# A change to a kernel

A Trainium2 kernel in raw Bass. Each change is traced through the code before it is run; then its result is given, and at the end why.

## The inputs

From the reference program:

~~~python
D_MODEL = 1024
BATCH = 1
SEQ = 1024
DEPTH = 1
DEC_BATCH = 8
DEC_SEQ = 4
PAST_LEN = 1024
PAGE_SIZE = 128
D_MIX = D_MODEL
MLA_HEADS = 8
QK_NOPE_DIM = 64
QK_ROPE_DIM = 32
QK_HEAD_DIM = QK_NOPE_DIM + QK_ROPE_DIM
V_HEAD_DIM = 64
Q_LORA_RANK = 256
KV_LORA_RANK = 128
MLA_WIDTH = MLA_HEADS * V_HEAD_DIM
RET_HEADS = 8
RET_DK = 64
RET_DV = 64
RET_WIDTH = RET_HEADS * RET_DV
RET_CHUNK = 128
ROPE_THETA = 10000.0
QUERY_BLOCK = 128
IN_SIZES = (Q_LORA_RANK, KV_LORA_RANK, QK_ROPE_DIM, RET_HEADS * RET_DK, RET_HEADS * RET_DK, RET_HEADS * RET_DV, RET_WIDTH)
D_IN = sum(IN_SIZES)
PEER_KEYS = 128
PEER_EXPERTS = PEER_KEYS * PEER_KEYS
PEER_HEADS = 8
PEER_QDIM = 256
PEER_TOPK = 16
PEER_BLOCK = 256
EPS = 1e-6
kernel_name = "hymba_mla_retnet_peer_step"
_drawn_inputs = setup_inputs
def setup_inputs(seed: int = 0) -> dict:
    key = jax.random.key(seed)
    ks = jax.random.split(key, 24)
    n_pages = PAST_LEN // PAGE_SIZE
    n_used = DEC_BATCH * n_pages
    n_pool = n_used + n_used // 4
    def nrm(k, shape, scale):
        return jax.random.normal(k, shape, jnp.float32) * scale
    def gain(k, shape):
        return 1.0 + 0.02 * jax.random.normal(k, shape, jnp.float32)
    page_table = jax.random.permutation(ks[0], n_pool)[:n_used].reshape(DEC_BATCH, n_pages).astype(jnp.int32)
    return {
        'x_prompt': nrm(ks[1], (BATCH, SEQ, D_MODEL), 1.0),
        'x_sample': nrm(ks[2], (DEC_BATCH, DEC_SEQ, D_MODEL), 1.0),
        'cache_kv_latent': nrm(ks[3], (DEPTH, n_pool, PAGE_SIZE, KV_LORA_RANK), 1.0),
        'cache_k_rope': nrm(ks[4], (DEPTH, n_pool, PAGE_SIZE, QK_ROPE_DIM), 1.0),
        'state_ret': nrm(ks[5], (DEPTH, DEC_BATCH, RET_HEADS, RET_DK, RET_DV), 0.5),
        'page_table': page_table,
        'attn_norm_w': gain(ks[6], (DEPTH, D_MODEL)),
        'w_in': nrm(ks[7], (DEPTH, D_MODEL, D_IN), D_MODEL ** -0.5),
        'q_a_norm_w': gain(ks[8], (DEPTH, Q_LORA_RANK)),
        'w_uq': nrm(ks[9], (DEPTH, Q_LORA_RANK, MLA_HEADS * QK_HEAD_DIM), Q_LORA_RANK ** -0.5),
        'q_norm_w': gain(ks[10], (DEPTH, QK_HEAD_DIM)),
        'kv_a_norm_w': gain(ks[11], (DEPTH, KV_LORA_RANK)),
        'w_ukv': nrm(ks[12], (DEPTH, KV_LORA_RANK, MLA_HEADS * (QK_NOPE_DIM + V_HEAD_DIM)), KV_LORA_RANK ** -0.5),
        'k_norm_w': gain(ks[13], (DEPTH, QK_HEAD_DIM)),
        'ret_norm_w': gain(ks[14], (DEPTH, RET_WIDTH)),
        'w_o': nrm(ks[15], (DEPTH, D_MIX, D_MODEL), D_MIX ** -0.5),
        'ffn_norm_w': gain(ks[16], (DEPTH, D_MODEL)),
        'w_peer_q': nrm(ks[17], (DEPTH, D_MODEL, PEER_HEADS * PEER_QDIM), D_MODEL ** -0.5),
        'peer_sub_keys1': nrm(ks[18], (DEPTH, PEER_KEYS, PEER_QDIM // 2), (PEER_QDIM // 2) ** -0.5),
        'peer_sub_keys2': nrm(ks[19], (DEPTH, PEER_KEYS, PEER_QDIM // 2), (PEER_QDIM // 2) ** -0.5),
        'peer_u': nrm(ks[20], (DEPTH, PEER_EXPERTS, D_MODEL), D_MODEL ** -0.5),
        'peer_v': nrm(ks[21], (DEPTH, PEER_EXPERTS, D_MODEL), 0.3),
    }
def setup_inputs(seed=0):
    import zlib
    import numpy as np
    out = dict(_drawn_inputs(seed))
    spreads = {}
    factors = {'q_a_norm_w': 8.0,
     'q_norm_w': 7.205,
     'k_norm_w': 8.0,
     'ret_norm_w': 3.692,
     'ffn_norm_w': 2.708}
    for name, (base, spread) in spreads.items():
        noise = np.random.default_rng([zlib.crc32(name.encode()), seed]).standard_normal(out[name].shape)
        drawn = base * np.exp(spread * noise) if base else spread * noise
        out[name] = __import__('jax').numpy.asarray(drawn.astype(out[name].dtype))
    for name, factor in factors.items():
        out[name] = (out[name] * factor).astype(out[name].dtype)
    return out
~~~

## The kernel

This version passes the check below. Parts that the changes do not touch are left out, as marked.

~~~python
from contextlib import ExitStack
import concourse.bass as bass
from concourse import mybir
ALU = mybir.AluOpType
ACT = mybir.ActivationFunctionType
F32 = mybir.dt.float32
I32 = mybir.dt.int32
U32 = mybir.dt.uint32
AX_X = mybir.AxisListType.X
P = 128
D = 1024
DC = D // P
TILES = 8
ST = 32
SEQS, STEPS = 8, 4
PAGES = 8
H = 8
NOPE, ROPE = 64, 32
QK = NOPE + ROPE
QR, KVR = 256, 128
LAT = QR + KVR + ROPE
K = 16
SLOTS = H * K
GROUPS, GS = 4, 32
U_RING, V_RING = 8, 9
PIECE = 256
N_IN, N_LAT, N_O, N_PQ = 10, 2, 4, 8
O_0 = N_IN + N_LAT
PQ_0 = O_0 + N_O
PIECES = PQ_0 + N_PQ
S_TILE = 1
B_TILES = (2, 3)
EPS = 1e-6
SCALE = QK ** -0.5
LOWEST = -3.0e38
class Steps:
    def __init__(self, eng, sem):
        self.eng, self.sem, self.n, self.last = eng, sem, 0, None
    def done(self, instruction):
        instruction.then_inc(self.sem, 1)
        self.n += 1
        self.last = (self.sem, self.n)
    def raises(self, instruction, sem, value):
        instruction.then_inc(sem, 1)
        self.last = (sem, value)
    def wait(self, behind=0):
        if self.last is None:
            return
        sem, value = self.last
        if behind:
            assert sem is self.sem
            if value > behind:
                self.eng.wait_ge(sem, value - behind)
        else:
            self.eng.wait_ge(sem, value)
    def close(self):
        self.wait()
# ... lines 58 to 61 left out
def piece_order():
    order = []
# ... lines 64 to 85 stand in the diff
                        attn_w, weights, qa_w, q_w, kva_w, w_ukT, k_w, ret_w,
                        ffn_w, keys1T, keys2T, up_rows, down_rows,
# ... lines 88 to 92 left out
    with ExitStack() as ctx:
        mix_rows = nc.dram_tensor("mix_rows", (ST, D), F32).ap()
        def sb(name, shape, dt=F32):
            return ctx.enter_context(nc.sbuf_tensor(name, shape, dt))
        def sem(name):
            return ctx.enter_context(nc.semaphore(name))
        ps = ctx.enter_context(nc.psum_tensor("ps", [P, 8, 512], F32))
        acc = ps[:, 0:2, :]
        def bank(i, n=P, w=512):
            return ps[0:n, 2 + i, 0:w]
        ident = sb("ident", [P, P])
        attn_wc = sb("attn_wc", [P, DC])
# ... lines 105 to 116 left out
        resid = sb("resid", [P, D])
        rope_t = sb("rope_t", [P, 192])
        table = sb("table", [P, D])
        wbuf = sb("wbuf", [P, 2, DC, PIECE])
        xT = sb("xT", [P, DC, P])
        mix = sb("mix", [P, D])
        ss = sb("ss", [P, 4])
        lat = sb("lat", [P, LAT])
# ... lines 125 to 129 left out
        rq = qT[:, 0:4, :].rearrange("p h q -> p (h q)")
        rk = qT[:, 4:8, :].rearrange("p h q -> p (h q)")
        rv = sb("rv", [P, 512])
        th = sb("th", [P, 512])
        R = sb("R", [P, 4, 64])
        root_x = sb("root_x", [P, 16])
# ... lines 136 to 153 left out
        junk = arena[:, 3072:4096]
# ... lines 155 to 198 left out
        spare_k = kT[:, :, 512:1024]
        spare_v = vN[:, 4:8, :].rearrange("p t c -> p (t c)")
        def of_s(t, one, other):
            return one if t == TILES else other
        QT = spare_v[:, 0:256].rearrange("p (b h s) -> p b h s", b=SEQS, h=H)
        QPC = spare_v[:, 256:512]
# ... lines 205 to 214 left out
        x_s = spare_v[0:ST, 1024:2048]
        Rs = spare_k[:, 0:4, :].rearrange("p r (b v) -> p r b v", b=SEQS)
        wkT = spare_k[:, 4, :].rearrange("p (r l) -> p r l", r=4)
        rope_s = spare_k[:, 5, 0:192]
        cross_s = spare_k[:, 5, 192:256].rearrange("p (h b) -> p h b", h=H)
        same_s = spare_k[:, 5, 256:264]
        dec_state_s = spare_k[:, 5, 264:268]
# ... lines 222 to 227 stand in the diff
        osq_s = x_s[:, 512:1024]
        qflat = qT[:, :, :].rearrange("p h q -> p (h q)")
# ... lines 230 to 235 left out
        kpT = rv[:, :].rearrange("p (b c) -> p b c", b=2)
        kp, kpt = th[:, 0:256], th[:, 256:512]
        rpages = xT[:, 0:4].rearrange("p c q -> p (c q)").rearrange("p (j c) -> p j c", j=PAGES)
        cnew = xT[0:STEPS, 4:8]
        QPT = h_cur[:, :].rearrange("p (q b h s) -> p q b h s", q=4, b=SEQS, h=H)
# ... lines 241 to 257 left out
        piece_done = sem("piece_done")
        vec = sem("vector_steps")
        act_s = sem("scalar_steps")
        squares = sem("squares")
        wide_ready = sem("wide_ready")
        turned = sem("turned")
        xT_a = sem("xT_a")
        xT_b = sem("xT_b")
# ... lines 266 to 269 left out
        th_ready = sem("th_ready")
        rg_ready = sem("rg_ready")
        rotated = sem("rotated")
# ... lines 273 to 318 left out
        y_stored = sem("y_stored")
        R_stored = sem("R_stored")
# ... lines 321 to 326 stand in the diff
        s_pages_in = sem("s_pages_in")
        raw_taken = sem("raw_taken")
# ... lines 329 to 367 left out
        PROJECT = [3, 3, 3, 3, 3, 5]
        QKV = [3, 2, 3, 3, 2, 2]
# ... lines 370 to 376 stand in the diff
        PEER = [[2, 2], [2, 2], [2, 1], [2, 2], [2, 2], [1, 2], [2, 2], [1, 2], [2, 2]]
        TURN_OVER = 4
        def sites():
            bounds = []
            for t in range(TILES + 1):
                at = (t - 1) * SLOTS + sum(sum(two) for two in PEER[TURN_OVER:])
                if t < TILES:
                    sizes = FRONTS[t]
# ... lines 385 to 387 left out
                for n in sizes + before + after:
                    at += n
                    bounds.append(max(at, 0))
            assert at == SLOTS * TILES + GS, at
# ... lines 392 to 407 left out
        def _(sp):
            def load_tile(t):
                if t:
                    sp.wait_ge(h_moved, t)
                    sp.wait_ge(wide_ready, wide_no(t - 1, 2))
                if t == TILES:
                    sp.dma_start(resid[0:ST], x_sample).then_inc(tile_in, 16)
                    sp.wait_ge(s_mix_out, 16 * 2)
                    sp.dma_start(mix[0:ST], mix_rows).then_inc(s_mix_in, 16)
                    return
                sp.dma_start(resid[:], x_prompt[t * P:(t + 1) * P, :]).then_inc(tile_in, 16)
                sp.dma_start(rope_t[:], rope_rows[t * P:(t + 1) * P, :]).then_inc(tile_in, 16)
                sp.dma_start(table[:], decay_in).then_inc(tile_in, 16)
            def load_piece(t, w):
                at = PIECE_AT[t, w]
                if at >= 2:
                    sp.wait_ge(piece_done, at - 1)
                n = {N_IN: 2 * 768, N_IN + 1: 2 * 512}.get(w, DC * PIECE)
                sp.dma_start(piece_of(t, w)[:, 0:n], weights[w][:, 0:n]).then_inc(w_in_buf[at % 2], 16)
            def store_latents(t, latent, pe, n):
                sp.wait_ge(lat_ready, in_order(t) + 1)
                sp.dma_start(latent, latn[0:n, QR:QR + KVR]).then_inc(lat_stored, 16)
                sp.dma_start(pe, lat[0:n, QR + KVR:LAT]).then_inc(lat_stored, 16)
            def load_mask(t):
                sp.wait_ge(inner_ready, in_order(t) + 1)
                sp.dma_start(table[:, 0:(t + 1) * P], mask_rows[:, (TILES - 1 - t) * P:TILES * P]).then_inc(mask_in, 16)
# ... lines 434 to 448 stand in the diff
                load_piece(t, O_0)
                if t == B_TILES[0]:
                    load_piece(t, O_0 + 1)
# ... lines 452 to 454 left out
                if t != B_TILES[0]:
                    load_piece(t, O_0 + 1)
                if t == S_TILE:
# ... lines 458 to 462 left out
                    sp.wait_ge(s_mla_taken, 1)
                    sp.dma_start(mix_rows[:, 0:512], mla_s).then_inc(s_mix_out, 16)
# ... lines 465 to 470 stand in the diff
                        load_pages(B_TILES.index(t + 1), w - PQ_0 - 2)
            def store_y(t):
# ... lines 473 to 480 left out
            def page_no(b, j):
                return sp.value_load(ptab[0:1, b * PAGES + j:b * PAGES + j + 1], min_val=0, max_val=cache_latent.shape[0] - 1)
# ... lines 483 to 501 left out
            def load_sample(i):
                if i == 0:
                    for dst, src in ((x_s, x_sample), (rope_s[0:ST], rope_rows[TILES * P:TILES * P + ST, :]), (wkT, w_ukT),
                                     (cross_s[0:ST], s_decay_cross), (same_s[0:ST], s_same),
                                     (dec_state_s, s_decay_state), (dec_k_s[0:ST], s_decay_k),
                                     (dec_in_s[0:ST], s_decay_in), (mask4, mask_new)):
                        sp.dma_start(dst, src).then_inc(s_const_in, 16)
                else:
                    for b in range(SEQS):
                        sp.dma_start(Rs[:, i - 1, b, :], state[b, 2 * i - 2:2 * i].rearrange("h k v -> (h k) v")).then_inc(s_state_in, 16)
            def load_pages_tables(i):
                sp.wait_ge(scores_ready, H * B_TILES[i] + 5)
                sp.dma_start(rpages, rope_pages).then_inc(s_pages_in, 16)
                sp.wait_ge(lat_stored, 32 * (S_TILE + 2))
# ... lines 516 to 518 left out
            def store_states():
# ... lines 520 to 524 left out
                sp.dma_start(mix_rows[:, 512:1024], th[0:ST]).then_inc(s_mix_out, 16)
            load_tile(0)
            for dst, src in ((ident, eye), (attn_wc, attn_w)):
                sp.dma_start(dst[:], src).then_inc(first_in, 16)
            for w in range(2):
                load_piece(0, w)
            for dst, src in ((kva_wb, kva_w.partition_broadcast(P)), (qa_wc, qa_w),
# ... lines 532 to 535 left out
                sp.dma_start(dst[:], src).then_inc(const_in, 16)
# ... lines 537 to 551 left out
        def _(pool):
# ... lines 553 to 564 left out
            def v_rows(t, g, j):
# ... lines 566 to 568 left out
                at = g * GS + (j if t == TILES else (j % 4) * 8 + j // 4)
# ... lines 570 to 586 left out
        def _(pe):
# ... lines 588 to 595 left out
            def v_round(t, g, r):
# ... lines 597 to 601 left out
                for half in range(2):
                    for c in range(4):
                        v = t * SLOTS + g * GS + 4 * r + c
                        at = (4 * r + c if t == TILES else 8 * c + r) * GS
                        if half == 0:
                            pe.wait_ge(v_in[v % V_RING], 16 * (v // V_RING + 1))
                        mm = pe.matmul(acc[32 * c:32 * c + 32, half, :], (Zs if t == TILES else Z)[:, at:at + GS],
                                       v_ring[:, v % V_RING, half * 512:(half + 1) * 512], start=False, stop=last)
# ... lines 610 to 617 stand in the diff
                    mm = pe.transpose(ps[:, 2 + c // 4, (c % 4) * P:(c % 4) * P + n],
                                      src[0:n, c * P:(c + 1) * P], ident[0:n, 0:n])
                mm.then_inc(turned, 1)
# ... lines 621 to 641 stand in the diff
                        slots()
                    if w == 5:
                        latents(t, n)
            def project(t, w, n):
                cols = LAT - PIECE if w == 1 else PIECE
                piece(t, w, ps[0:n, 2 + IN_BANK[w], (w % 2) * PIECE:(w % 2) * PIECE + cols], n, cols)
            def latents(t, n):
                pe.wait_ge(lat_ready, in_order(t) + 1)
                for c in range(3):
                    mm = pe.transpose(ps[:, 3, c * P:c * P + n], latn[0:n, c * P:(c + 1) * P], ident[0:n, 0:n])
                mm.then_inc(latT_ps, 1)
            def weights_landed(t, w):
# ... lines 654 to 659 stand in the diff
                for g, b in ((0, 2), (1, 1)):
                    for c in range(2):
                        mm = pe.matmul(bank(b, n, 384), latT[:, c, 0:n], uq[:, c, g * 384:(g + 1) * 384],
                                       start=(c == 0), stop=(c == 1))
                mm.then_inc(piece_done, 1)
            def heads_turn(t):
                pe.wait_ge(qk_ready, t + 1)
                pe.wait_ge(inner_ready, in_order(t) + 1)
                pe.wait_ge(R_ready, t + 2)
                for h in range(H):
                    mm = pe.transpose(ps[0:QK, 2 + (0, 5)[h // 4], (h % 4) * P:(h % 4 + 1) * P], qbuf[:, h, :], ident[:])
                mm.then_inc(qT_ps, 1)
                for h in range(H):
                    mm = pe.transpose(ps[0:QK, 2 + (3, 4)[h // 4], (h % 4) * P:(h % 4 + 1) * P], kbuf[:, h, :], ident[:])
# ... lines 674 to 679 left out
            def retention_inner(t, n):
                pe.wait_ge(rT_ready, in_order(t) + 1)
# ... lines 682 to 687 left out
            def retention_out(t, n):
                pe.wait_ge(inner_ready, in_order(t) + 1)
# ... lines 690 to 693 left out
            def qkv_and_retention(t, slots):
                queries(t, P)
                weights_landed(t, N_IN + 1)
                pe.wait_ge(rotated, in_order(t) + 1)
# ... lines 698 to 700 left out
                mm.then_inc(kv_ps if t in B_TILES else piece_done, 1)
                slots()
                pe.wait_ge(rg_ready, in_order(t) + 1)
# ... lines 704 to 725 left out
            def attention(t, s):
                if s < H:
                    if s == 0:
                        pe.wait_ge(o_taken, in_order(t) + 1)
# ... lines 730 to 767 left out
            def peer(t, s, n, slots):
# ... lines 769 to 771 left out
                for j in range(2):
                    if s < H:
# ... lines 774 to 778 left out
                        if j == 1:
                            mm.then_inc(piece_done, 1)
# ... lines 781 to 825 left out
            def page_scores(b, frees_piece):
# ... lines 827 to 831 left out
                for j in range(PAGES + 1):
# ... lines 833 to 837 left out
                    if frees_piece and j == 0:
                        mm.then_inc(piece_done, 1)
                    mm = pe.matmul(ps[0:n, 5, j * 32:(j + 1) * 32], k, qr.rearrange("p h s -> p (h s)"), start=False, stop=True)
                mm.then_inc(sT_ps, 1)
            def batch_softmax(i, slots):
# ... lines 843 to 846 left out
                pe.transpose(ps[:, 5, 304:304 + STEPS], sT[0:STEPS, PAGES].rearrange("p b c -> p (b c)"),
                             ident[0:STEPS, 0:STEPS]).then_inc(s_ps, 1)
# ... lines 849 to 852 left out
                pe.transpose(ps[0:STEPS, 5, 0:P], prob[:, 1024:1028], ident[:]).then_inc(s_pT_ps, 1)
# ... lines 854 to 866 left out
                pe.transpose(ps[:, 5, 2 * P:3 * P], ol[:, :], ident[:]).then_inc(s_oT_ps, 1)
            def sample_batch(i, slots):
# ... lines 869 to 871 left out
                pe.wait_ge(wide_ready, wide_no(t, 1))
# ... lines 873 to 883 left out
                if i == 1:
# ... lines 885 to 887 left out
                    mm.then_inc(piece_done, 1)
                    pe.wait_ge(s_mla_taken, 1)
# ... lines 890 to 896 stand in the diff
                pe.wait_ge(s_q_ready, 1)
                for r in range(4):
                    pe.transpose(ps[:, 2, r * 32:(r + 1) * 32], mix_s[0:n, r * P:(r + 1) * P], ident[0:n, 0:n])
                for h in range(H):
                    pe.transpose(ps[:, 3, h * 32:(h + 1) * 32], qp4[0:n, h * P:(h + 1) * P], ident[0:n, 0:n])
                pe.transpose(ps[0:64, 4, 0:32], kp2n[0:n, :], ident[0:n, 0:n]).then_inc(s_q_ps, 1)
# ... lines 903 to 927 left out
                for h in range(H):
# ... lines 929 to 932 left out
                    if h == 0:
                        pe.wait_ge(inner_ready, in_order(t) + 1)
# ... lines 935 to 938 left out
                pe.wait_ge(o_taken, in_order(t) + 1)
# ... lines 940 to 966 left out
        def _(act):
            own = Steps(act, act_s)
            def gelu(t, g):
                act.wait_ge(dot_done, t * SLOTS + (g + 1) * GS)
                at = slice(g * GS, (g + 1) * GS)
                act.activation(gelus[:, at], dots[:, at], ACT.Gelu).then_inc(gelu_done, 1)
# ... lines 973 to 987 left out
            def put_y(t):
# ... lines 989 to 991 left out
                own.wait()
# ... lines 993 to 1001 left out
            def turned_copy(t, j, n, scale):
                act.wait_ge(turned, turn_no(t, j))
                own.wait()
                if scale is None:
                    src = bank(1).rearrange("p (c q) -> p c q", c=4)[:, :, 0:n]
                    own.raises(act.activation(xT[:, 4:8, 0:n], src, ACT.Copy), xT_b, turn_no(t, j))
                else:
                    for c in range(4):
                        ins = act.activation(xT[:, 4 + c, 0:n], bank(1, P, c * P + n)[:, c * P:], ACT.Copy, scale=scale[:, 4 + c:5 + c])
                        if c < 3:
                            own.done(ins)
                    own.raises(ins, xT_b, turn_no(t, j))
            def square_sum(src, n, width, at, wide=junk):
                own.wait()
                out = wide if width == D else junk_lat
                return act.activation(out[0:n, 0:width], src, ACT.Square, accum_out=ss[0:n, at:at + 1])
            def norm_in(t, n):
                if t == TILES:
                    act.wait_ge(s_const_in, 16 * 9)
                else:
# ... lines 1022 to 1045 stand in the diff
                own.done(act.activation(sqq[0:n, 0:384], bank(2, n, 384), ACT.Square))
                return act.activation(sqq[0:n, 384:768], bank(1, n, 384), ACT.Square)
            def qkv(t):
                own.done(q_squares(t, P))
                if t in B_TILES:
                    act.wait_ge(kv_ps, B_TILES.index(t) + 1)
                else:
                    act.wait_ge(piece_done, PIECE_AT[t, N_IN + 1] + 1)
                own.raises(act.activation(sqk, bank(3), ACT.Square), squares, square_no(t, 3))
                for g, b in ((0, 2), (1, 1)):
                    own.done(act.activation(qbuf[:, 4 * g:4 * g + 4], bank(b, P, 384).rearrange("p (h d) -> p h d", h=4), ACT.Copy))
                own.raises(act.activation(kbuf[:, :, 0:NOPE], bank(3).rearrange("p (h d) -> p h d", h=H), ACT.Copy), raw_ready, t + 1)
                own.raises(act.activation(vN[:, t, :], bank(4), ACT.Copy), v_ready, t + 1)
# ... lines 1059 to 1064 left out
            def retention(t, n, banks):
                act.wait_ge(rT_ps, in_order(t) + 1)
                own.wait()
                rqT_, rkT_ = of_s(t, (rqT_s, rkT_s), (rqT, rkT))
                if t == TILES:
                    act.wait_ge(acc_set, S_TILE)
# ... lines 1071 to 1073 left out
            def attention(t, s):
                if s < H:
                    act.wait_ge(scores_ready, H * t + s + 1)
                    w = (t + 1) * P
                    own.raises(act.activation(scores[:, s % 2, 0:w], scores[:, s % 2, 0:w], ACT.Exp, bias=nb[:, s:s + 1],
                                              scale=SCALE, accum_out=sums[:, s:s + 1]), prob_ready, H * t + s + 1)
# ... lines 1080 to 1091 left out
            def h_squares(t, n):
# ... lines 1093 to 1096 left out
                own.wait()
                own.raises(act.activation(h_cur[0:n], resid[0:n], ACT.Copy), h_moved, t + 1)
            def peer(t, s, n):
                if s < H:
                    act.wait_ge(piece_done, PIECE_AT[t, PQ_0 + s] + 1)
# ... lines 1102 to 1104 left out
                    dst = pq[:, s % 2, :].rearrange("p (j q) -> p j q", j=2)[:, :, 0:n]
                    own.raises(act.activation(dst, src, ACT.Copy), pq_ready, H * t + s + 1)
            def copy_keys(t, s, n):
                if s >= 1:
# ... lines 1109 to 1112 left out
                    own.raises(act.activation(sS[0:n, h % 2], ps[0:n, 6 + h % 2, 0:256].rearrange("p (j k) -> p j k", j=2), ACT.Copy),
                               keys_copied, H * t + h + 1)
            def gate_exps(t, n):
                act.wait_ge(gate_in, t + 1)
                own.raises(act.activation(gate_x[0:n], gate_x[0:n], ACT.Exp), gate_exp, t + 1)
            def out_and_peer(t, n, slots, following):
# ... lines 1119 to 1125 left out
                turned_copy(t, 2, n, None)
                slots()
# ... lines 1128 to 1133 stand in the diff
                    slots()
            def project(t, n, slots):
# ... lines 1136 to 1141 stand in the diff
                        gate_exps(t - 1, P)
                    if w % 2 == 1:
                        slots()
                values_and_gates(t, n)
            def prompt_front(t, slots):
                project(t, P, slots)
# ... lines 1148 to 1150 left out
                retention(t, P, (5, 0))
                slots()
# ... lines 1153 to 1160 stand in the diff
                    slots()
                if t == S_TILE:
# ... lines 1163 to 1168 left out
            def pages_turned(b):
# ... lines 1170 to 1172 left out
                own.wait()
# ... lines 1174 to 1187 left out
            def scores_copied(b):
                act.wait_ge(sT_ps, b + 1)
                c = b % BATCH
                own.wait()
                own.done(act.activation(sT[:, 0:PAGES, c, :], ps[:, 5, 0:256].rearrange("p (j c) -> p j c", j=PAGES), ACT.Copy))
                own.raises(act.activation(sT[0:STEPS, PAGES, c, :], ps[0:STEPS, 5, 256:288], ACT.Copy), sT_copied, b + 1)
            def batch_softmax(i, slots):
                slots()
                act.wait_ge(s_max, i + 1)
                own.wait()
# ... lines 1198 to 1206 left out
            def sample_batch(i, slots):
# ... lines 1208 to 1217 left out
                    scores_copied(b)
                batch_softmax(i, slots)
# ... lines 1220 to 1226 stand in the diff
                slots()
                retention(t, n, (3, 4))
# ... lines 1229 to 1232 left out
            def sample_rest(slots):
# ... lines 1234 to 1237 left out
                own.wait()
                own.done(act.activation(xn[:, 0, 0:512], bank(0), ACT.Copy))
                own.raises(act.activation(xn[:, 0, 512:1024], bank(1), ACT.Copy), xn_spread, 1)
# ... lines 1241 to 1252 left out
        def _(dve):
            own = Steps(dve, vec)
            def do(instruction_of, *args, behind=0, **kwargs):
                own.wait(behind)
                own.done(instruction_of(*args, **kwargs))
            def do_signal(sem_, value, instruction_of, *args, behind=0, **kwargs):
                own.wait(behind)
                own.raises(instruction_of(*args, **kwargs), sem_, value)
# ... lines 1261 to 1268 left out
            def make_coefs(t, g):
                at = slice(g * GS, (g + 1) * GS)
# ... lines 1271 to 1288 left out
            def hand_numbers(t, g):
                if t >= 2 and g == 0:
                    dve.wait_ge(v_done, SLOTS * (t - 1))
                at = slice(g * GS, (g + 1) * GS)
                do_signal(handed, group_no(t, g) + 1, dve.transpose, codesT[:, t % 2, at], codes[:, t % 2, at])
            def hand_sample():
                t = TILES
                do_signal(sample_f, 1, dve.tensor_copy, mix[0:ST, 0:P], codes[0:ST, 0])
# ... lines 1297 to 1303 left out
            def turned_copy(t, j, n, scale):
                dve.wait_ge(turned, turn_no(t, j))
                src, dst = bank(0).rearrange("p (c q) -> p c q", c=4)[:, :, 0:n], xT[:, 0:4, 0:n]
                if scale is None:
                    do_signal(xT_a, turn_no(t, j), dve.tensor_copy, dst, src)
                else:
# ... lines 1310 to 1316 stand in the diff
                else:
                    do_signal(wide_ready, wide_no(t, 0), dve.tensor_scalar, mix[0:n], resid[0:n], root_y[0:n, 0:1], None, ALU.mult)
            def rotate(dst, src, cos, sin, tmp, shape, signal=None):
                half = shape[-1] // 2
                do(dve.tensor_tensor, tmp, src, cos, ALU.mult)
                do(dve.tensor_tensor, dst[:, :, 0:half], src[:, :, half:], sin[:, :, 0:half], ALU.mult, behind=1)
                do(dve.tensor_tensor, dst[:, :, half:], src[:, :, 0:half], sin[:, :, half:], ALU.mult, behind=2)
                if signal:
                    do_signal(*signal, dve.tensor_tensor, dst, dst, tmp, ALU.add)
                else:
                    do(dve.tensor_tensor, dst, dst, tmp, ALU.add)
            def heads(ap, d=64):
                return ap.rearrange("p (h d) -> p h d", d=d)
# ... lines 1330 to 1338 stand in the diff
                do(dve.tensor_scalar, root_x[0:n, 0:1], ss[0:n, 1:2], 1.0 / QR, EPS, ALU.mult, ALU.add)
                do(dve.tensor_scalar, root_x[0:n, 1:2], ss[0:n, 2:3], 1.0 / KVR, EPS, ALU.mult, ALU.add)
                root(n, 2)
                if t:
                    dve.wait_ge(lat_stored, 32 * in_order(t))
                do(dve.tensor_scalar, latn[0:n, 0:QR], lat[0:n, 0:QR], root_y[0:n, 0:1], None, ALU.mult)
                do_signal(lat_ready, in_order(t) + 1, dve.scalar_tensor_tensor, out=latn[0:n, QR:], in0=lat[0:n, QR:QR + KVR],
                          scalar=root_y[0:n, 1:2], in1=kva_wb[0:n], op0=ALU.mult, op1=ALU.mult)
            def latents_turned(t, n):
                dve.wait_ge(latT_ps, in_order(t) + 1)
                src = ps[:, 3, 0:384].rearrange("p (c q) -> p c q", c=3)
                do(dve.tensor_tensor, latT[:, 0:2, 0:n], src[:, 0:2, 0:n], over(qa_wc[:], 2, [P, 2, n]), ALU.mult)
                do_signal(latT_ready, in_order(t) + 1, dve.tensor_copy, of_s(t, latTn, latT[:, 2])[:, 0:n], src[:, 2, 0:n])
            def norm_queries(n, from_psum):
                rows = rope_s if from_psum else rope_t
# ... lines 1354 to 1362 left out
            def rotated_key(dst, n):
                rows = rope_s if n == ST else rope_t
# ... lines 1365 to 1367 left out
            def qkv(t, slots):
                do_signal(kd_ready, t + 1, dve.tensor_tensor, heads(kd), heads(rk[:]), over(dec_k[:], 2, [P, H, 64]), ALU.mult)
                slots()
                dve.wait_ge(squares, square_no(t, 3))
# ... lines 1372 to 1408 left out
            def retention_decay(t):
                dve.wait_ge(inner_ps, in_order(t) + 1)
# ... lines 1411 to 1419 left out
            def retention_sum(t):
                dve.wait_ge(o_ps, in_order(t) + 1)
                do_signal(o_taken, in_order(t) + 1, dve.tensor_tensor, oret, bank(1), oret, ALU.add)
            def attention(t, s):
                if s == 0:
                    dve.wait_ge(mask_in, 16 * (t + 1))
                if s < H:
                    dve.wait_ge(scores_ps, H * t + s + 1)
                    own.wait()
# ... lines 1429 to 1445 left out
            def out(t, n, slots):
                if t == TILES:
                    dve.wait_ge(tile_in, 48 * TILES + 16)
                dve.wait_ge(piece_done, PIECE_AT[t, O_0 + 1] + 1)
                do(dve.tensor_tensor, resid[0:n, 0:512], resid[0:n, 0:512], bank(2, n), ALU.add)
                slots()
                dve.wait_ge(piece_done, PIECE_AT[t, O_0 + 3] + 1)
                do_signal(h_ready, t + 1, dve.tensor_tensor, resid[0:n, 512:], resid[0:n, 512:], bank(3, n), ALU.add)
            def norm_ffn(t, n):
                dve.wait_ge(squares, square_no(t, 4))
# ... lines 1456 to 1491 left out
            def gate_logits(t, n):
# ... lines 1493 to 1497 left out
                do(dve.tensor_tensor, gates[0:n, t % 2].rearrange("p (h k) -> p h k", h=H), gate_x[0:n],
                   over(ms8[0:n, 0:8], 2, [n, H, K]), ALU.mult)
            HEADS_HERE = 6
            def out_and_peer(t, n, slots, following):
# ... lines 1502 to 1510 left out
                here = HEADS_HERE if following else H
# ... lines 1512 to 1517 stand in the diff
                        slots()
# ... lines 1519 to 1527 stand in the diff
                    do(dve.tensor_scalar, ret_wb[:], ret_wb[:], 0.5, None, ALU.mult)
                slots()
                latents(t, n)
                slots()
                head_before(6)
                slots()
                head_before(7)
                slots()
                latents_turned(t, n)
                slots()
                if 0 < t < TILES:
                    gate_logits(t - 1, P)
# ... lines 1540 to 1547 stand in the diff
                qkv(t, slots)
# ... lines 1549 to 1556 left out
                slots()
                for s in range(H + 2):
# ... lines 1559 to 1566 stand in the diff
                if t in B_TILES:
                    sample_batch(B_TILES.index(t), slots)
# ... lines 1569 to 1571 left out
            def sample_queries(slots):
                t, n = TILES, ST
                do(dve.tensor_tensor, heads(kd[0:n]), heads(rk[0:n]), over(dec_k_s[0:n], 2, [n, H, 64]), ALU.mult)
                dve.wait_ge(squares, square_no(t, 3))
                do(dve.tensor_reduce, ms8[0:n, 0:8], heads(sqq[0:n], QK), AX_X, ALU.add)
                do(dve.tensor_scalar, root_x[0:n, 0:8], ms8[0:n, 0:8], 1.0 / QK, EPS, ALU.mult, ALU.add)
                root(n, 8)
                norm_queries(n, True)
                do(dve.tensor_tensor, heads(mix_s[0:n, 0:512]), qbuf[0:n, :, 0:NOPE], over(k_wb[0:n, 0:NOPE], 1, [n, H, NOPE]), ALU.mult)
# ... lines 1581 to 1585 left out
                dve.wait_ge(acc_set, S_TILE)
# ... lines 1587 to 1593 left out
                for a in range(2):
                    src = bank(2 + a, P, 128).rearrange("p (r b s) -> p b r s", r=4, b=SEQS)
                    dst = QT.rearrange("p b (r a) s -> p a b r s", a=2)[:, a]
# ... lines 1597 to 1600 left out
            def sample_retention(slots):
                t, n = TILES, ST
                dve.wait_ge(inner_ps, in_order(t) + 1)
                for g, b in ((0, 0), (1, 5)):
                    src = heads(bank(b, n), P)[:, :, 0:n]
                    dmat = half(dec_in_s[0:n].rearrange("p (h i) -> p h i", h=H), g)
                    own.wait()
# ... lines 1608 to 1634 left out
                dve.wait_ge(o_ps, in_order(t) + 1)
# ... lines 1636 to 1697 left out
            def sample_batch(i, slots):
# ... lines 1699 to 1704 left out
                for q in range(4):
                    of = slice(32 * q, 32 * q + 32)
                    dst, src = QPT[of, q], QPC[of].rearrange("p (b h s) -> p b h s", b=SEQS, h=H)
# ... lines 1708 to 1722 left out
                if i == 1:
                    dve.wait_ge(piece_done, PIECE_AT[t, N_IN + 1] + 1)
                    do_signal(s_mla_taken, 1, dve.tensor_copy, mla_s, bank(0, ST))
                slots()
# ... lines 1727 to 1733 stand in the diff
                slots()
            def sample_rest(slots):
# ... lines 1736 to 1741 left out
            norm_in(0, P)
# ... lines 1743 to 1835 left out
        args.append(nc.dram_tensor(name, a.shape, mybir.dt.from_np(a.dtype), kind="ExternalInput").ap())
    for name, shape in outs.items():
        args.append(nc.dram_tensor(name, shape, F32, kind="ExternalOutput").ap())
# ... lines 1839 to 1844 left out
~~~

## The check

Each version is built for the chip and then run in the instruction-level simulator with its race detector on. The run must end, and the outputs must be finite and agree with the reference within bounds. A version can fail by a data race, a semaphore race, a deadlock, NaN or inf, wrong values, a read of memory that it has not written, or a refusal by the build. The simulator fills memory that was never written with NaN and refuses most reads of bytes that still belong to an earlier tile.

## Change 1, to the kernel above

~~~diff
--- before.py
+++ after.py
@@ -64,22 +64,20 @@
     for t in range(TILES):
         order += [(t, w) for w in range(O_0)]
         if t == S_TILE:
-            order += [(TILES, w) for w in range(O_0 - 1)]
+            order += [(TILES, N_IN)]
         order += [(t, w) for w in range(O_0, PIECES)]
     return order + [(TILES, w) for w in range(O_0, PIECES)]
 PIECE_AT = {tw: i for i, tw in enumerate(piece_order())}
 def in_order(t):
     return S_TILE + 1 if t == TILES else t + (t > S_TILE)
 def turn_no(t, j):
-    if t == TILES:
-        return 3 * S_TILE + 2 if j == 0 else 3 * TILES + j + 1
-    return 3 * t + j + 1 + ((t, j) > (S_TILE, 0))
+    return 3 * t + j + 1 - (t == TILES)
 def wide_no(t, j):
     return 3 * t + j + 1 - 2 * (t == TILES)
 def square_no(t, j):
     if t == TILES:
-        return 4 * S_TILE + 3 + j if j < 4 else 4 * TILES + 4
-    return 4 * t + j + 3 * ((t, j) > (S_TILE, 3))
+        return 4 * TILES + 4 if j == 4 else 4 * S_TILE + (2 if j == 1 else 3 + j)
+    return 4 * t + j + ((t, j) > (S_TILE, 1)) + 2 * ((t, j) > (S_TILE, 3))
 def over(ap, axis, shape):
     return ap.unsqueeze(axis).to_broadcast(shape)
 def hybrid_decoder_step(nc, x_prompt, x_sample, cache_latent, cache_rope, state, page_table,
@@ -222,6 +220,13 @@
         dec_k_s = spare_k[:, 5, 268:276]
         dec_in_s = spare_k[:, 6, 0:256]
         xn_s = xn[:, S_TILE % 2]
+        xT_s = spare_k[:, 7, 0:256].rearrange("p (c t) -> p c t", c=DC)
+        q_lat_s, kv_lat_s = spare_k[0:ST, 6, 256:512], spare_k[0:ST, 7, 256:256 + LAT - QR]
+        rq_s, rk_s = x_s[:, 0:512], x_s[:, 512:1024]
+        rv_s, rg_s = xn_s[0:ST, 0:512], xn_s[0:ST, 512:1024]
+        S_PIECES = [q_lat_s, kv_lat_s] + [a[:, i * PIECE:(i + 1) * PIECE] for a in (rq_s, rk_s, rv_s, rg_s) for i in range(2)]
+        def s_piece_bank(w):
+            return ps[0:ST, 2 + (0 if w < 8 else 2), (w % 2) * PIECE:(w % 2) * PIECE + S_PIECES[w].shape[1]]
         qp4 = xn[:, S_TILE % 2]
         mix_s = xT[:, :, :].rearrange("p c q -> p (c q)")
         crossv_s = x_s[:, 0:512]
@@ -321,6 +326,9 @@
         kv_ps = sem("kv_ps")
         s_const_in = sem("s_const_in")
         s_x_ready = sem("s_x_ready")
+        s_turned = sem("s_turned")
+        s_xT = sem("s_xT")
+        s_proj_taken = sem("s_proj_taken")
         s_mla_taken = sem("s_mla_taken")
         s_mix_out = sem("s_mix_out")
         s_mix_in = sem("s_mix_in")
@@ -370,7 +378,7 @@
         ATTEND = [4] * H + [5, 5]
         OUT = [4, 4, 4, 2, 2, 2]
         FRONTS = {t: PROJECT + QKV + ATTEND + OUT for t in range(TILES)}
-        FRONTS[1] = [3, 2, 3, 2, 3, 3] + [2] * 6 + [1] * H + [2, 2] + [3, 3, 4, 3, 4, 4, 4, 4, 4, 3, 3, 2, 3] + [2, 2, 2, 2, 1, 2]
+        FRONTS[1] = [3, 4, 4, 4, 4, 4] + [2] * 6 + [1] * H + [2, 2] + [4, 3, 4, 3, 4, 4, 4, 4, 3, 4] + [2, 2, 2, 2, 1, 2]
         FRONTS[2] = [3, 2, 3, 2, 3, 3] + [2] * 6 + [1, 2, 1, 1, 2, 1, 1, 1, 1, 1] + [3] + [3, 3, 2] * BATCH + [3, 2, 2, 2] + [2, 2, 2, 2, 1, 2]
         FRONTS[3] = [3, 2, 3, 2, 3, 3] + [2] * 6 + [1, 2, 1, 2, 1, 2, 1, 1, 2, 1] + [2] + [3, 3, 2] * BATCH + [3, 2, 2, 1] + [2, 2, 2, 2, 1, 2]
         LAST = [9, 9, 5, 3, 3, 3] + [3, 3] * H + [2, 2] + [58]
@@ -434,15 +442,14 @@
             def front(t):
                 for w in range(0 if t else 2, O_0):
                     load_piece(t, w)
-                    if t == S_TILE and 2 <= w < 7:
-                        load_sample(w - 2)
+                    if t == S_TILE and 2 <= w < 6:
+                        load_sample(w - 1)
                 if t >= 2:
                     store_y(t - 2)
                 store_latents(t, lat_prompt[t * P:(t + 1) * P, :], pe_prompt[t * P:(t + 1) * P, :], P)
                 load_mask(t)
                 if t == S_TILE:
-                    for w in range(O_0 - 1):
-                        load_piece(TILES, w)
+                    load_piece(TILES, N_IN)
                     store_latents(TILES, lat_sample, pe_sample, ST)
                 if t in B_TILES:
                     load_pages_tables(B_TILES.index(t))
@@ -465,6 +472,8 @@
                 for w in range(O_0 + 2, PQ_0 + 2):
                     load_piece(t, w)
                 load_tile(t + 1)
+                if t + 1 == S_TILE:
+                    load_sample(0)
                 for w in range(PQ_0 + 2, PIECES):
                     load_piece(t, w)
                     if t + 1 in B_TILES:
@@ -610,8 +619,8 @@
                         if half == 1:
                             mm.then_inc(v_done, 1)
             def turn(t, j, src, n):
-                if t == TILES and j < 2:
-                    pe.wait_ge(*((s_x_ready, 1), (s_mix_in, 16))[j])
+                if t == TILES and j == 1:
+                    pe.wait_ge(s_mix_in, 16)
                 else:
                     pe.wait_ge(wide_ready, wide_no(t, j))
                 for c in range(DC):
@@ -621,21 +630,43 @@
             def xT_copied(t, j):
                 pe.wait_ge(xT_a, turn_no(t, j))
                 pe.wait_ge(xT_b, turn_no(t, j))
+            def turn_sample():
+                pe.wait_ge(s_x_ready, 1)
+                for c in range(DC):
+                    mm = pe.transpose(ps[:, 5, c * ST:(c + 1) * ST], xn_s[0:ST, c * P:(c + 1) * P], ident[0:ST, 0:ST])
+                mm.then_inc(s_turned, 1)
+            def sample_piece(w):
+                if w == 0:
+                    pe.wait_ge(s_xT, 1)
+                if w >= 2:
+                    pe.wait_ge(s_proj_taken, w - 1)
+                cols = S_PIECES[w].shape[1]
+                for c in range(DC):
+                    mm = pe.matmul(s_piece_bank(w), xT_s[:, c], wbuf[:, PIECE_AT[S_TILE, w] % 2, c, 0:cols],
+                                   start=(c == 0), stop=(c == DC - 1))
+                mm.then_inc(piece_done, 1)
             def piece(t, w, out, n, cols=PIECE):
                 if w in (0, O_0):
                     xT_copied(t, 0 if w == 0 else 1)
                 weights_landed(t, w)
                 for c in range(DC):
                     mm = pe.matmul(out, xT[:, c, 0:n], wbuf[:, PIECE_AT[t, w] % 2, c, 0:cols], start=(c == 0), stop=(c == DC - 1))
-                mm.then_inc(piece_done, 1)
+                if t == S_TILE and w < N_IN:
+                    sample_piece(w)
+                else:
+                    mm.then_inc(piece_done, 1)
             IN_BANK = (2, 2, 3, 3, 4, 4, 5, 5, 0, 0)
             def project_all(t, n, slots):
-                turn(t, 0, of_s(t, xn_s, mix), n)
+                turn(t, 0, mix, n)
+                if t == S_TILE:
+                    turn_sample()
                 slots()
                 for w in range(N_IN):
-                    if t == TILES and w == 4:
-                        pe.wait_ge(wide_ready, wide_no(S_TILE, 1))
-                    if 0 < t < TILES and w == 4:
+                    if t == S_TILE and w == 2:
+                        pe.wait_ge(s_xT, 1)
+                    if t == S_TILE and w == 8:
+                        pe.wait_ge(s_proj_taken, 8)
+                    if t and w == 4:
                         pe.wait_ge(keys_copied, H * t)
                     project(t, w, n)
                     if w % 2 == 1:
@@ -654,6 +685,8 @@
                 at = PIECE_AT[t, w]
                 pe.wait_ge(w_in_buf[at % 2], 16 * (at // 2 + 1))
             def queries(t, n):
+                if t == S_TILE:
+                    pe.wait_ge(s_proj_taken, N_IN)
                 pe.wait_ge(latT_ready, in_order(t) + 1)
                 weights_landed(t, N_IN)
                 uq = uq_of(t)
@@ -890,7 +923,10 @@
                 slots()
             def sample_mixer(slots):
                 t, n = TILES, ST
-                project_all(t, n, slots)
+                pe.wait_ge(wide_ready, wide_no(S_TILE, 1))
+                latents(t, n)
+                for _ in range(3):
+                    slots()
                 queries(t, n)
                 slots()
                 pe.wait_ge(rg_ready, in_order(t) + 1)
@@ -1022,24 +1058,35 @@
                     act.wait_ge(tile_in, 48 * (t + 1))
                     if t >= 3:
                         act.wait_ge(y_stored, 16 * (t - 2))
-                own.raises(square_sum(of_s(t, x_s, resid)[0:n, :], n, D, 0, of_s(t, xn_s, junk)), squares, square_no(t, 1))
+                own.raises(square_sum(of_s(t, x_s, resid)[0:n, :], n, D, of_s(t, 1, 0), of_s(t, xn_s, junk)), squares, square_no(t, 1))
             def lat_squares(t, n):
-                act.wait_ge(piece_done, PIECE_AT[t, 1] + 1)
+                if t < TILES:
+                    act.wait_ge(piece_done, PIECE_AT[t, 1] + 1)
                 if t:
                     act.wait_ge(lat_stored, 32 * in_order(t))
                 own.wait()
-                own.done(act.activation(lat[0:n, :], bank(2, n, LAT), ACT.Copy))
+                if t < TILES:
+                    own.done(act.activation(lat[0:n, :], bank(2, n, LAT), ACT.Copy))
+                else:
+                    own.done(act.activation(lat[0:n, 0:QR], q_lat_s, ACT.Copy))
+                    own.done(act.activation(lat[0:n, QR:LAT], kv_lat_s, ACT.Copy))
                 own.done(square_sum(lat[0:n, 0:QR], n, QR, 1))
                 own.done(square_sum(lat[0:n, QR:QR + KVR], n, KVR, 2))
                 own.raises(square_sum(lat[0:n, QR + KVR:LAT], n, ROPE, 3), squares, square_no(t, 2))
             def values_and_gates(t, n):
-                act.wait_ge(piece_done, PIECE_AT[t, 7] + 1)
+                if t < TILES:
+                    act.wait_ge(piece_done, PIECE_AT[t, 7] + 1)
                 own.wait()
-                own.done(act.activation(rv[0:n, :], bank(5, n), ACT.Copy))
-                act.wait_ge(piece_done, PIECE_AT[t, 9] + 1)
+                own.done(act.activation(rv[0:n, :], of_s(t, rv_s, bank(5, n)), ACT.Copy))
+                if t < TILES:
+                    act.wait_ge(piece_done, PIECE_AT[t, 9] + 1)
                 if t == S_TILE + 1:
                     act.wait_ge(s_mix_out, 16)
-                own.raises(act.activation(th[0:n, :], bank(0, n), ACT.Tanh, scale=0.5), th_ready, in_order(t) + 1)
+                own.raises(act.activation(th[0:n, :], of_s(t, rg_s, bank(0, n)), ACT.Tanh, scale=0.5), th_ready, in_order(t) + 1)
+            def take_sample_piece(w):
+                act.wait_ge(piece_done, PIECE_AT[S_TILE, w] + 1)
+                own.wait()
+                own.raises(act.activation(S_PIECES[w], s_piece_bank(w), ACT.Copy), s_proj_taken, w + 1)
             def q_squares(t, n):
                 act.wait_ge(piece_done, PIECE_AT[t, N_IN] + 1)
                 own.wait()
@@ -1128,6 +1175,8 @@
                 for s in range(H + 1):
                     if s == 4 and following:
                         norm_in(t + 1, following)
+                        if t + 1 == S_TILE:
+                            norm_in(TILES, ST)
                     copy_keys(t, s, n)
                     slots()
                     peer(t, s, n)
@@ -1136,6 +1185,8 @@
                 turned_copy(t, 0, n, attn_wc)
                 slots()
                 for w in range(N_IN):
+                    if t == S_TILE:
+                        take_sample_piece(w)
                     if w == 1:
                         lat_squares(t, n)
                     if w == N_IN - 1 and 0 < t < TILES:
@@ -1153,8 +1204,6 @@
                 slots()
                 slots()
                 heads_turned(t)
-                if t == S_TILE:
-                    norm_in(TILES, ST)
                 slots()
                 for s in range(H + 2):
                     attention(t, s)
@@ -1220,7 +1269,10 @@
                 slots()
             def sample_mixer(slots):
                 t, n = TILES, ST
-                project(t, n, slots)
+                lat_squares(t, n)
+                values_and_gates(t, n)
+                for _ in range(3):
+                    slots()
                 own.raises(q_squares(t, n), squares, square_no(t, 3))
                 slots()
                 slots()
@@ -1310,7 +1362,8 @@
                     do_signal(xT_a, turn_no(t, j), dve.tensor_tensor, dst, src, over(scale[:, 0:4], 2, [P, 4, n]), ALU.mult)
             def norm_in(t, n):
                 dve.wait_ge(squares, square_no(t, 1))
-                do(dve.tensor_scalar, root_x[0:n, 0:1], ss[0:n, 0:1], 1.0 / D, EPS, ALU.mult, ALU.add)
+                at = of_s(t, 1, 0)
+                do(dve.tensor_scalar, root_x[0:n, 0:1], ss[0:n, at:at + 1], 1.0 / D, EPS, ALU.mult, ALU.add)
                 root(n, 1)
                 if t == TILES:
                     do_signal(s_x_ready, 1, dve.tensor_scalar, xn_s[0:n], x_s[0:n], root_y[0:n, 0:1], None, ALU.mult)
@@ -1330,9 +1383,10 @@
             def half(ap, a):
                 return ap.rearrange("p (r a) d -> p a r d", a=2)[:, a]
             def rotate_retention(t, n, w, b, dst, signal=None):
-                dve.wait_ge(piece_done, PIECE_AT[t, w - 1] + 1)
+                if t < TILES:
+                    dve.wait_ge(piece_done, PIECE_AT[t, w - 1] + 1)
                 rows = of_s(t, rope_s, rope_t)
-                rotate(heads(dst[0:n]), heads(bank(b, n)), over(rows[0:n, 64:128], 1, [n, H, 64]),
+                rotate(heads(dst[0:n]), heads(of_s(t, (rq_s, rk_s)[b - 3], bank(b, n))), over(rows[0:n, 64:128], 1, [n, H, 64]),
                        over(rows[0:n, 128:192], 1, [n, H, 64]), heads(ropet[0:n]), [n, H, 64], signal)
             def latents(t, n):
                 dve.wait_ge(squares, square_no(t, 2))
@@ -1512,6 +1566,8 @@
                 for s in range(H + 1):
                     if s == HEADS_HERE and following:
                         norm_in(t + 1, following)
+                        if t + 1 == S_TILE:
+                            norm_in(TILES, ST)
                     if 1 <= s <= here:
                         peer(t, s - 1, n, slots)
                     else:
@@ -1519,9 +1575,13 @@
                     slots()
             def project(t, n, slots):
                 def head_before(h):
-                    if 0 < t < TILES:
+                    if t:
                         peer(t - 1, h, P, lambda: None)
                 turned_copy(t, 0, n, attn_wc)
+                if t == S_TILE:
+                    dve.wait_ge(s_turned, 1)
+                    do_signal(s_xT, 1, dve.tensor_tensor, xT_s, ps[:, 5, 0:DC * ST].rearrange("p (c t) -> p c t", c=DC),
+                              over(attn_wc[:], 2, [P, DC, ST]), ALU.mult)
                 if t == 0:
                     dve.wait_ge(const_in, 16 * N_CONST)
                     dve.wait_ge(const_set, 2)
@@ -1540,8 +1600,10 @@
                 slots()
                 rotate_retention(t, n, 4, 3, rq)
                 rotate_retention(t, n, 6, 4, rk, (rotated, in_order(t) + 1))
+                gate(t, n)
+            def gate(t, n):
                 dve.wait_ge(th_ready, in_order(t) + 1)
-                do_signal(rg_ready, in_order(t) + 1, dve.scalar_tensor_tensor, out=th[0:n], in0=th[0:n], scalar=1.0, in1=bank(0, n),
+                do_signal(rg_ready, in_order(t) + 1, dve.scalar_tensor_tensor, out=th[0:n], in0=th[0:n], scalar=1.0, in1=of_s(t, rg_s, bank(0, n)),
                           op0=ALU.add, op1=ALU.mult)
             def prompt_front(t, slots):
                 project(t, P, slots)
@@ -1559,8 +1621,6 @@
                     attention(t, s)
                     if 1 <= s <= 4:
                         (group_mean, group_spread, group_root, group_gate)[s - 1](oret)
-                    if s == 6 and t == S_TILE:
-                        norm_in(TILES, ST)
                     slots()
                 if t == S_TILE:
                     sample_mixer(slots)
@@ -1727,7 +1787,14 @@
             def sample_mixer(slots):
                 t, n = TILES, ST
                 do(dve.memset, ones32[:], 1.0)
-                project(t, n, slots)
+                latents(t, n)
+                slots()
+                rotate_retention(t, n, 4, 3, rq)
+                slots()
+                latents_turned(t, n)
+                rotate_retention(t, n, 6, 4, rk, (rotated, in_order(t) + 1))
+                gate(t, n)
+                slots()
                 sample_queries(slots)
                 slots()
                 sample_retention(slots)
~~~

### Trace

1. Hunks in order.
- `piece_order`: within tile 1 the sample keeps only `(TILES, N_IN)`. `turn_no` and `square_no` are renumbered.
- New views: `xT_s`, `q_lat_s`, `kv_lat_s`, `rq_s`, `rk_s`, `rv_s`, `rg_s`, and `s_piece_bank` (ps bank 2 for w<8, else bank 4).
- Semaphores `s_turned`, `s_xT`, `s_proj_taken`.
- `FRONTS[1]`: new slot sizes.
- SP: `load_sample(0)` moves to tile 0, after `load_tile(1)`.
- PE: `turn_sample` (bank 5), `sample_piece`, waits in `project_all` and `queries`, shorter `sample_mixer`.
- ACT: sample `norm_in` uses `ss` column 1 and moves to tile 0. `take_sample_piece` is new, and lat, rv and th now come from SBUF.
- DVE: the same move, `s_xT`, rotate and gate from SBUF, `gate` split out.

2. Piece numbering. Tile 1 now adds 1 piece in place of 11. Both are odd, so later `PIECE_AT % 2` keeps its parity. Does `(TILES, w<10)` still get looked up? `lat_squares`, `values_and_gates` and `rotate_retention` guard with `t < TILES`; `project(TILES)` is gone on PE, ACT and DVE. `take_sample_piece` and `sample_piece` index `S_TILE`. No KeyError in the printed lines.

3. `piece_done` count. For t=1, w<10, `piece` leaves the increment to `sample_piece(w)`, whose last matmul raises it. One increment per piece remains, and it follows both uses of `wbuf`, so SP's `piece_done, at - 1` still protects the buffer.

4. `turn_no`. Tiles 0..7 give 1..24; the sample's j=1 gives 24+2-1=25 and j=2 gives 26. The removed sample turn no longer raises `turned`. `turn_sample` raises `s_turned` instead. Consistent.

5. `square_no` against ACT order: tile 0 gives 1..4; (1,1)=5; (8,1)=6; (1,2)=7; (1,3)=8; (8,2)=9; (8,3)=10; (1,4)=11; (2,1)=12; (7,4)=35; (8,4)=36. ACT raises exactly in that order, since both `norm_in` calls sit at s==4 of tile 0. It closes.

6. Slot sums for tile 1. Old: 16+12+8+4+44+11=95. New: 23+12+8+4+37+11=95. The mixer list shrinks from 13 to 10: six project slots become three on PE, ACT and DVE alike. The assertion on `at` holds.

7. Early load. SP issues `load_sample(0)` after `load_tile(1)`, before piece PQ_0+2. ACT waits `s_const_in, 16 * 9` at s==4; SP is not blocked by that wait. The DMAs go to `spare_v` and `spare_k`, whose prompt rows are for tiles 4 to 7. `mask4` is defined in left-out lines, so its earlier users cannot be seen.

8. `ss` column 1. ACT writes the sample's sum there. Could `lat_squares(1)` overwrite it before DVE reads? It waits `piece_done` of (1,1), which follows `sample_piece(0)`'s wait on `s_xT`, which DVE raises after `norm_in(TILES)`. Ordered.

9. `xn_s`. DVE writes it and raises `s_x_ready`; PE transposes it; DVE copies bank 5 to `xT_s` and raises `s_xT`. ACT writes `rv_s` from piece 6, after that chain. `rq_s` overwrites `x_s` after DVE's read by the same chain. Tile 0 uses `xn[:, 0]`, so the move one tile earlier does not meet its rows. The 8x32=256 columns of bank 5 fit.

10. Bank 5 as target. Main pieces 2 and 3 go to bank 5. PE waits `s_xT, 1` at w==2, after DVE's read. Earlier readers belong to tile 0's peer code, partly left out; the old w==2 wrote that bank with no wait of its own either, but much of that ordering is unseen.

11. Banks 2 and 4. `sample_piece(0)` writes bank 2 after `xT_copied` shows DVE's read finished. Main w=8 into bank 2 waits `s_proj_taken, 8`, so pieces 0..7 are taken. Sample piece 8 goes to bank 4; it waits 7, and ACT took piece 6 after `lat_squares` read that bank. `queries` waits `N_IN`=10 before reusing bank 4. Bytes are protected.

12. Same bank, other half. Does something order ACT's read of piece w-1 with PE's write of piece w? At w=1 no wait exists; at w=3 the wait is `s_proj_taken, 2`, which is piece 1 taken, while piece 2 in columns 0:256 may be under ACT's copy. Both are bank 2, partitions 0..31. At w=9 the same holds in bank 4. The Trainium skill's PSUM page calls such an overlap a collision whatever the columns. In time, PE first runs eight matmuls of main piece w and waits for its weights, after `piece_done` of w-1. ACT's copy of 256 columns is about 0.4 µs, so an idle ACT finishes first. After w=1 ACT has `lat_squares` and slots, so the copy of piece 2 can be late. The overlap is possible but not certain, and the bytes are disjoint.

13. `start=True` in half a bank: sample piece 1 clears the bits of bank 2, not the data. Piece 0's group has already closed, so its values stand.

14. Deadlock in tile 1's projection. ACT takes piece w before its slots. PE needs piece w-2 taken, which needs only an earlier `piece_done`. PE `latents` after w=5 needs DVE `latents`, which needs squares 7 from ACT at w==1. ACT's `gate_exps` at w==9 needs DVE, which does not wait for PE's piece 9 before it. No cycle.

15. Sample mixer without piece waits. ACT writes `rv` and `th` after tile 1's attention. ACT waited `scores_ready` for head 7; DVE's `group_gate` (s==4) precedes that on the chained queue, and PE's retention matmuls precede its scores. DVE overwrites `rq`/`rk` (views of `qT`) after `scores_ps` for head 7. ACT's `lat` write waits `lat_stored` 64, met by tiles 0 and 1. `junk_lat`'s placement is left out; ACT no longer waits for a sample turn before using it.

16. New operands. ACT and DVE read SBUF copies starting at partition 0; DVE's new multiply has one PSUM input. `rotate` reads `rq_s` and `rk_s` after squares 9, raised by ACT after all takes. `gate` reads `rg_s` after `th_ready`. PE `latents` into bank 3 waits `wide_ready` of (1,1). Shapes 256 and 160 match the copies.

17. Weighing. The numbering, slot sums, byte lifetimes and waits all close. The riskiest new access is ACT's half-bank copy beside PE's next sample piece: bytes are closed by `pe.wait_ge(s_proj_taken, w - 1)`, while bank exclusivity rests on timing. Next come the unseen placements of `mask4` and `junk_lat`. The forecast leans to a pass, with a PSUM bank conflict as the main alternative.

Verdict before the run: it passes the check (chance of passing: 60 in 100).

### Result

The version failed with a data race.

~~~text
PsumBankConflict: PSUM bank conflict (core 0): Activation READ(ps) and the earlier PE WRITE(ps) both use PSUM bank 2, partitions 0-31, and nothing orders them: the earlier instruction is PE instruction #411 and engine Activation is only synchronized with PE instructions through #401.
Prior Instruction I-11480 :  PE Matmult out=[dt.float32@ps_set+1280:[[4096, 32], [1, 160]]] in=[dt.float32@wbuf_set+2304:[[4096, 128], [1, 160]], dt.float32@kT_set+7712:[[8192, 128], [1, 32]]] start_tensor_calc=False stop_tensor_calc=False tile_size=(128, 32) tile_position=(0, 0) 
Current Instruction I-19603 : ACT Activation wait:S[xT_b]>=4 out=[dt.float32@kT_set+6912:[[8192, 32], [1, 256]]] in=[dt.float32@ps_set+1024:[[4096, 32], [1, 256]], 0, 1, 0] func=ActivationFunctionType.Copy  update:S[s_proj_taken]++1
~~~

## Trying a fix

Step 12 found it: `ps+1024`, 256 columns, is `take_sample_piece(0)`; `ps+1280`, 160 columns, is `sample_piece(1)`, PE #411. ACT knows PE only through #401. Pieces 3, 5, 7 and 9 repeat the slip, so every piece must wait for its predecessor's copy.

~~~diff
--- before.py
+++ after.py
@@ -639,6 +639,6 @@
                 if w == 0:
                     pe.wait_ge(s_xT, 1)
-                if w >= 2:
-                    pe.wait_ge(s_proj_taken, w - 1)
+                if w >= 1:
+                    pe.wait_ge(s_proj_taken, w)
                 cols = S_PIECES[w].shape[1]
                 for c in range(DC):
~~~

Sample piece `w` now starts after ACT has copied pieces 0 to `w - 1`, so neither bank 2 nor bank 4 is written beside that copy. ACT takes `w - 1` on a count already raised, so the direct waits form no cycle; only the left-out slot bodies could add one. No count or space total changes. The unseen placements of `mask4` and `junk_lat`, and the early loads, could still hide a second fault. Chance of passing: 77 in 100.

The patched version read memory that it had not written, or went out of bounds.

~~~text
RuntimeError: Attempt to read data for sbuf tensor gates (id: 62) accessed memory that's uninitialized
~~~

### A second try, on top of the first

The bank conflict is gone; a second fault that it hid now shows. The message names `gates`, read before any write, but gives no instruction. `gate_logits(0, P)` first writes it, after DVE's fifth `slots()` of tile 1's `project`. `sites` starts tile 1 at the 18 of `PEER[4:]`. The old sizes 3, 2, 3, 2, 3 bring the count to 31, below the group size `GS` of 32. The changed `FRONTS[1]` passes 32 in the fourth call, at 33, and reaches 37 in the fifth. Likely the left-out `make_coefs` then reads the gates of group 0 in that call. The fifth call must end near the boundary: the default `PROJECT` ends it at 33. `PROJECT + QKV` sums to 20 + 15 = 35, exactly the changed 23 + 12, so the later sizes may stay.

~~~diff
--- before.py
+++ after.py
@@ -379,5 +379,5 @@
         OUT = [4, 4, 4, 2, 2, 2]
         FRONTS = {t: PROJECT + QKV + ATTEND + OUT for t in range(TILES)}
-        FRONTS[1] = [3, 4, 4, 4, 4, 4] + [2] * 6 + [1] * H + [2, 2] + [4, 3, 4, 3, 4, 4, 4, 4, 3, 4] + [2, 2, 2, 2, 1, 2]
+        FRONTS[1] = PROJECT + QKV + [1] * H + [2, 2] + [4, 3, 4, 3, 4, 4, 4, 4, 3, 4] + [2, 2, 2, 2, 1, 2]
         FRONTS[2] = [3, 2, 3, 2, 3, 3] + [2] * 6 + [1, 2, 1, 1, 2, 1, 1, 1, 1, 1] + [3] + [3, 3, 2] * BATCH + [3, 2, 2, 2] + [2, 2, 2, 2, 1, 2]
         FRONTS[3] = [3, 2, 3, 2, 3, 3] + [2] * 6 + [1, 2, 1, 2, 1, 2, 1, 1, 2, 1] + [2] + [3, 3, 2] * BATCH + [3, 2, 2, 1] + [2, 2, 2, 2, 1, 2]
~~~

Tile 1 now meets the group boundary with the sizes that tiles 4 to 7 use in their projection and query parts, so `gates` should be written before group 0 needs it. The total stays 95, and the count after both parts stays 53. The fault was inferred through left-out slot code, and the early sample loads, `mask4` and `junk_lat` may still hide another one. Chance of passing: 72 in 100.

The patched version passed the check.

The run confirms that both reported faults are gone; it was not run on a chip. The order on banks 2 and 4 cures the conflict. The waits of pieces 2, 4 and 6 had the same gap as those of 3, 5, 7 and 9. Piece 8 did not need the stronger wait: it moves to bank 4, and `project_all` already waits for `s_proj_taken` to reach 8 before it. That the early reader of `gates` is `make_coefs` stays a guess at left-out lines. The sizes in `PROJECT` also pass 32, at 33 in the fifth call, before `gate_logits`, so passing 32 does not alone cause the early read; the exact count at which the read falls is not printed. PE gives up writing a piece beside ACT's previous copy, and tile 1 the change's first slot sizes.

## Why change 1 failed

The message and the PSUM page give the rule that decides the conflict: two engines in one bank and quadrant need an order, even at disjoint columns. Before the change the sample used `project`, whose `IN_BANK` moves on after every two pieces. ACT read such a bank only after its second piece: `lat_squares` waited for piece 1, and `values_and_gates` for pieces 7 and 9.

The second fault, as far as the printed lines allow an inference, has another rule. Slot sizes decide at which call DVE's work on a group falls, and a read that stands earlier in DVE's own program than the first write sees unwritten memory. No wait cures that; the read must be placed after the write, here by the sizes. Before the change, the smaller sizes in `FRONTS[1]` presumably did so; the reader stands in left-out lines.

On a chip (not run), an overlap in time raises `PSUM_COLLISION`, and the ACT read mostly returns wrong data. Whether a given run overlaps depends on timing.

The trace in hindsight. Step 12 found the exact pair and then let a duration decide: "an idle ACT finishes first" and "The overlap is possible but not certain". The check runs with the race detector on, and the detector asks for an order: its message says "nothing orders them". `if w >= 2:` shows that no wait stands before piece 1, so the report did not depend on ACT being slow.

Step 12 also listed only w=1, 3 and 9. Pieces 2, 4, 5, 6 and 7 have the same gap in `sample_piece`.

Step 6 checked the sum of `FRONTS[1]`, but not the running count against `GS` and the place of `gate_logits`. A correct total says nothing of when a group's work falls.

Step 11's "Bytes are protected" holds, but bytes are not the unit. Step 17's "waits all close" contradicts step 12, and the unordered pair found there should have led to a forecast of failure. The patched version passed once that order was supplied and tile 1 took the sizes of `PROJECT` and `QKV`.

To carry over. When a change lets two engines use one PSUM bank and quadrant, such as PE refilling one half while ACT drains the other, look for a wait, or a chain of waits, that orders their accesses; disjoint columns and estimated durations do not supply that order. When it also resizes slots, check the running count at each producer, not only the total.
